# A change to a kernel

A Trainium2 kernel in raw Bass. Each change is traced through the code before it is run; then its result is given, and at the end why.

## The inputs

From the reference program:

~~~python
D_MODEL = 2048
BATCH = 1
SEQ = 256
DEPTH = 1
DEC_BATCH = 8
DEC_SEQ = 1
PAST_LEN = 2048
PAGE_SIZE = 128
POOL_WIDTH = D_MODEL // 2
POOL_WINDOWS = (2, 4, 8, 16)
N_POOL_GROUPS = len(POOL_WINDOWS)
POOL_GROUP = POOL_WIDTH // N_POOL_GROUPS
POOL_HIST = max(POOL_WINDOWS) - 1
CONV_WIDTH = D_MODEL // 2
CONV_K = 3
CONV_HIST = CONV_K - 1
D_FF = 4 * D_MODEL
IN_WIDTH = POOL_WIDTH + 3 * CONV_WIDTH + 2 * D_MODEL
N_ADA = 6
ALPHA = (2 * DEPTH) ** 0.25
BETA = (8 * DEPTH) ** -0.25
LN_EPS = 1e-5
kernel_name = "gated_pool_shortconv_deepnorm_adaln_step"
_drawn_inputs = setup_inputs
def setup_inputs(seed: int = 0) -> dict:
    key = jax.random.key(seed)
    ks = jax.random.split(key, 32)
    f32 = jnp.float32
    def nrm(k, shape, s):
        return jax.random.normal(k, shape, f32) * s
    d = {}
    d["x_prompt"] = nrm(ks[0], (BATCH, SEQ, D_MODEL), 1.0)
    d["x_sample"] = nrm(ks[1], (DEC_BATCH, DEC_SEQ, D_MODEL), 1.0)
    d["state_pool"] = nrm(ks[2], (DEPTH, DEC_BATCH, POOL_HIST, POOL_WIDTH), 1.0)
    d["state_conv"] = nrm(ks[3], (DEPTH, DEC_BATCH, CONV_HIST, CONV_WIDTH), 1.0)
    d["c_prompt"] = nrm(ks[4], (BATCH, D_MODEL), 1.0)
    d["c_sample"] = nrm(ks[5], (DEC_BATCH, D_MODEL), 1.0)
    d["w_ada"] = nrm(ks[6], (DEPTH, D_MODEL, N_ADA * D_MODEL), 0.3 * D_MODEL ** -0.5)
    d["b_ada"] = nrm(ks[7], (DEPTH, N_ADA * D_MODEL), 0.02)
    d["w_in"] = nrm(ks[8], (DEPTH, D_MODEL, IN_WIDTH), D_MODEL ** -0.5)
    d["pool_grp_w"] = nrm(ks[9], (DEPTH, N_POOL_GROUPS, POOL_GROUP, POOL_GROUP), POOL_GROUP ** -0.5)
    d["pool_scale"] = 1.0 + nrm(ks[10], (DEPTH, POOL_WIDTH), 0.1)
    d["conv_w"] = nrm(ks[11], (DEPTH, CONV_K, CONV_WIDTH), CONV_K ** -0.5)
    d["w_pool_up"] = nrm(ks[12], (DEPTH, POOL_WIDTH, D_MODEL), POOL_WIDTH ** -0.5)
    d["w_conv_up"] = nrm(ks[13], (DEPTH, CONV_WIDTH, D_MODEL), CONV_WIDTH ** -0.5)
    d["w_o"] = nrm(ks[14], (DEPTH, D_MODEL, D_MODEL), BETA * D_MODEL ** -0.5)
    d["ln1_g"] = 1.0 + nrm(ks[15], (DEPTH, D_MODEL), 0.05)
    d["ln1_b"] = nrm(ks[16], (DEPTH, D_MODEL), 0.02)
    d["w_ff1"] = nrm(ks[17], (DEPTH, D_MODEL, D_FF), D_MODEL ** -0.5)
    d["b_ff1"] = nrm(ks[18], (DEPTH, D_FF), 0.02)
    d["w_ff2"] = nrm(ks[19], (DEPTH, D_FF, D_MODEL), BETA * D_FF ** -0.5)
    d["b_ff2"] = nrm(ks[20], (DEPTH, D_MODEL), 0.02)
    d["ln2_g"] = 1.0 + nrm(ks[21], (DEPTH, D_MODEL), 0.05)
    d["ln2_b"] = nrm(ks[22], (DEPTH, D_MODEL), 0.02)
    return d
def setup_inputs(seed=0):
    import zlib
    import numpy as np
    out = dict(_drawn_inputs(seed))
    spreads = {}
    factors = {'pool_scale': 7.652, 'ln1_b': 2.88, 'b_ff1': 8.0, 'b_ff2': 8.0, 'ln2_b': 2.831}
    for name, (base, spread) in spreads.items():
        noise = np.random.default_rng([zlib.crc32(name.encode()), seed]).standard_normal(out[name].shape)
        drawn = base * np.exp(spread * noise) if base else spread * noise
        out[name] = __import__('jax').numpy.asarray(drawn.astype(out[name].dtype))
    for name, factor in factors.items():
        out[name] = (out[name] * factor).astype(out[name].dtype)
    return out
~~~

## The kernel

This version passes the check below. Parts that the changes do not touch are left out, as marked.

~~~python
from contextlib import ExitStack
import concourse.bass as bass
from concourse import mybir
F32 = mybir.dt.float32
F32R = mybir.dt.float32r
ALU = mybir.AluOpType
ACT = mybir.ActivationFunctionType
ds = bass.ds
P = 128
D = 2048
PROMPT = 256
NS = 8
TOK = PROMPT + NS
SEQS = 1 + NS
# ... lines 15 to 23 left out
KC = 4
UC = 512
MT = UC // P
US = KC * UC
RAW = 4
HL = 2
BANKS = 4
AR = 2
ADA_UNITS = D // P // KC
# ... lines 33 to 35 left out
HW = 2 * UC
# ... lines 37 to 49 left out
GROUP = 3
# ... lines 51 to 56 left out
V_BADA, V_BFF2, V_G2 = 128, 224, 240
V_B2 = 256
V_ALL = 272
# ... lines 60 to 62 left out
X_FIRST = 2
V_PS, S_PS = 192, 336
SH1, SC1, GA1, SH2, SC2, GA2 = (NT * i for i in range(6))
LATE_TILES = (GA1 + 4, SC2 + 4, SC2 + 8, GA2)
MIX_TILES = (SH2 + 4, SC2 + 12)
C_AT = (GROUP - 1) * SEQS
# ... lines 69 to 73 left out
C_ID, C_SEL = 0, 128
C_FIX = C_SEL + GROUP * SEQS
C_HIST = C_FIX + 64
C_ALL = C_HIST + 4 * NS
POOL_HI, POOL_LO, WIN, CONV_HI, MIX_LO = 0, 8, 16, 16, 24
Z, XC, BC, CC = 0, 8, 16, 24
MIX_HI, H_LO = 16, 16
V_AT = 32
def build_layer(nc, a, o):
    with ExitStack() as ctx:
        def sb(name, shape, dt=F32):
            return ctx.enter_context(nc.sbuf_tensor(name, shape, dt))
# ... lines 86 to 89 left out
        def sem(name):
            return ctx.enter_context(nc.semaphore(name))
        raw = sb("raw", [P, RAW, US])
        w_hi = sb("w_hi", [P, HL, US], F32R)
# ... lines 94 to 97 left out
        X = sb("X", [P, NT, TOK])
        at_u = here()
        Uf = sb("Uf", [P, 2 * NT, TOK])
        U = overlay("U", [P, 2 * NT, TOK], F32R, at_u)
# ... lines 102 to 105 left out
        PB = sb("PB", [P, 2 * NT, TOK])
        H = overlay("H", [P, 2 * NT, TOK], F32R, at_p)
# ... lines 108 to 110 left out
        vec = sb("vec", [P, V_ALL])
        ada = sb("ada", [P, 6 * NT, SEQS])
        c_t = sb("c_t", [P, NT, C_AT + 32])
        at_row = here()
        ada_row = sb("ada_row", [P, UC])
        cst = sb("cst", [P, C_ALL])
# ... lines 117 to 128 left out
        first_ada = [[eight_tiles(PB, 8 * u) for u in range(ADA_UNITS)],
# ... lines 130 to 147 left out
        early_sum, last_sum, off_sq, guess, var = (Uf[:, 16 + i, :] for i in range(5))
        banks = ctx.enter_context(nc.psum_tensor("main", [P, BANKS, 512], F32))
        bank = [banks[:, i, :] for i in range(BANKS)]
        ps_ada = ctx.enter_context(nc.psum_tensor("ps_ada", [P, 512], F32))
        ps_adat = ctx.enter_context(nc.psum_tensor("ps_adat", [P, 512], F32))
        ps_a = ctx.enter_context(nc.psum_tensor("ps_a", [P, 512], F32))
        ps_b = ctx.enter_context(nc.psum_tensor("ps_b", [P, 512], F32))
        raw_landed = [sem(f"raw_landed{i}") for i in range(RAW)]
        ada_landed = [sem(f"ada_landed{i}") for i in range(AR)]
        first_landed = [sem(f"first_landed{i}") for i in range(2 * ADA_UNITS)]
        gap_landed = [sem(f"gap_landed{i}") for i in range(GAP_ADA)]
        c_landed, x_landed, rest_landed, vec_landed, hist_landed = (
            sem("c_landed"), sem("x_landed"), sem("rest_landed"), sem("vec_landed"), sem("hist_landed"))
# ... lines 161 to 166 stand in the diff
        psum_free = sem("psum_free")
        ada_used = sem("ada_used")
        row_copied = sem("row_copied")
        adat_ready = sem("adat_ready")
        ada_ready = sem("ada_ready")
        c_t_psum, c_t_ready = sem("c_t_psum"), sem("c_t_ready")
        vec_psum, vec_ready = sem("vec_psum"), sem("vec_ready")
        hist_psum, hist_copied, hist_ready = sem("hist_psum"), sem("hist_copied"), sem("hist_ready")
        more_vec_landed, more_x_landed = sem("more_vec_landed"), sem("more_x_landed")
        x_psum, x_ready = sem("x_psum"), sem("x_ready")
        zeroed = sem("zeroed")
        u_ready = sem("u_ready")
        z_ready, proj_ready = sem("z_ready"), sem("proj_ready")
        state_psum, state_staged = sem("state_psum"), sem("state_staged")
        gates_ready, sig_ready, x_scaled = sem("gates_ready"), sem("sig_ready"), sem("x_scaled")
        pooled_ready, yp_ready, yc_ready, mixed_ready = (
            sem("pooled_ready"), sem("yp_ready"), sem("yc_ready"), sem("mixed_ready"))
        avg_ready, ln_in, ln_mean, ln_d, ln_sq, ln_sums, ln_moment, ln_var, ln_std, ln_norm = (
            sem("avg_ready"), sem("ln_in"), sem("ln_mean"), sem("ln_d"), sem("ln_sq"), sem("ln_sums"),
            sem("ln_moment"), sem("ln_var"), sem("ln_std"), sem("ln_norm"))
        u2_coef, u2_hi_ready, u2_ready, res_ready, sum_zeroed = (
            sem("u2_coef"), sem("u2_hi_ready"), sem("u2_ready"), sem("res_ready"), sem("sum_zeroed"))
        r_ready, h_hi_ready, h_ready = sem("r_ready"), sem("h_hi_ready"), sem("h_ready")
        y_tiles, y_psum, y_by_act, y_by_dve = sem("y_tiles"), sem("y_psum"), sem("y_by_act"), sem("y_by_dve")
        mask_ready, rows_landed, rows_ready = sem("mask_ready"), sem("rows_landed"), sem("rows_ready")
        off_ready, off_parts, off_rows, std_part, std_rows = (
            sem("off_ready"), sem("off_parts"), sem("off_rows"), sem("std_part"), sem("std_rows"))
        col_psum, col_ready, std_inv = sem("col_psum"), sem("col_ready"), sem("std_inv")
        ys_ready, ys_psum, ys_copied = sem("ys_ready"), sem("ys_psum"), sem("ys_copied")
        state_out, stage_out, y_out = sem("state_out"), sem("stage_out"), sem("y_out")
        more_vec = G[:, 0:2, :]
        def vector_rows(name):
            src = a[name][0]
            return (src.rearrange("k (r n) -> (k r) n", n=P) if len(src.shape) == 2
                    else src.rearrange("(r n) -> r n", n=P))
        def rows(w):
            return w.rearrange("(u c p) n -> u p c n", c=KC, p=P)
        w_ada, w_in, w_pu, w_cu, w_o, w_ff1, w_ff2 = (
            rows(a[n][0]) for n in ("w_ada", "w_in", "w_pool_up", "w_conv_up", "w_o", "w_ff1", "w_ff2"))
        w_grp = a["pool_grp_w"][0].rearrange("g (c p) n -> g p c n", p=P)
        ada_u = slots
        w_half = a["w_in"][0].rearrange("(h c p) n -> h p c n", c=2, p=P)
        gap_slot = [ada_u[:, 0], ada_u[:, 1], eight_tiles(Uf, 0), eight_tiles(PB, 8),
                    eight_tiles(PB, 16), eight_tiles(PB, 24), eight_tiles(PB, 0)]
# ... lines 211 to 216 stand in the diff
        def wait_y_copied(eng, k):
            if k in by_dve:
                eng.wait_ge(y_by_dve, by_dve.index(k) + 1)
            else:
                eng.wait_ge(y_by_act, by_act.index(k) + 1)
        def landed(n):
            return 16 * (n + 1)
        def slot_free(n):
            return n + 1
        def split_slot_free(n):
            return (n + 1) * MT
        def done(n, m=MT - 1):
# ... lines 229 to 243 left out
        def _(sp):
            def load_main(s, n, src, size=US):
                sp.wait_ge(unit_split, slot_free(n))
                chunks = size // src.shape[-1]
                dst = raw[:, s, 0:size].rearrange("p (c n) -> p c n", c=chunks)
                sp.dma_start(dst, src).then_inc(raw_landed[s], 16)
            def load_ada(b, u, col):
                s = u % AR
                sp.wait_ge(ada_used, slot_free(ADA_UNITS * (b - 2) + u))
                sp.dma_start(ada_u[:, s], w_ada[u][:, :, ds(col, UC)]).then_inc(ada_landed[s], 16)
# ... lines 254 to 256 left out
            def load_first(b, u):
                for h, tile in enumerate((SH1, SC1)):
                    col = (tile + 2 * b) * P
                    sp.dma_start(first_ada[b][u][:, :, h * 2 * P:(h + 1) * 2 * P],
                                 w_ada[u][:, :, col:col + 2 * P]).then_inc(first_landed[ADA_UNITS * b + u], 16)
            def load_in(n):
                if n < 2 * HU:
                    load_main(n % RAW, n, w_half[n // HU][:, :, half_cols(n)])
                else:
                    load_main(n % RAW, n, w_in[0][:, :, n * UC:(n + 1) * UC])
            sp.dma_start(raw[0:SEQS - NS, 3, :], a["c_prompt"]).then_inc(c_landed, 16)
# ... lines 268 to 275 stand in the diff
            sp.dma_start(first[:, :, UC:HW], w_half[0][:, :, UC:HW]).then_inc(raw_landed[0], 16)
            load_in(1)
            load_in(2)
            sp.wait_ge(c_t_psum, 1)
            for u in range(ADA_UNITS - 1):
                load_first(1, u)
                load_in(3 + u)
            load_first(1, ADA_UNITS - 1)
            load_pair(2, 1, (SH1 + 4) * P)
            load_in(6)
            load_in(7)
            for t in range(2):
                sp.dma_start(x_rows[:, t, UC:D], xp[t][:, UC:D]).then_inc(rest_landed, 16)
# ... lines 289 to 323 left out
            def load_gap(k):
                if k in gap_after:
                    sp.wait_ge(ada_used, gap_used(gap_after[k]))
                elif k < 2:
                    sp.wait_ge(ada_used, gap_used(-1))
                elif k < GAP_HELD:
                    sp.wait_ge(part_done, done(U_WO - 1))
                else:
                    sp.wait_ge(part_done, done(U_FF - 1))
                col = (GA2 + 4 + k // ADA_UNITS * 4) * P
                sp.dma_start(gap_slot[k], w_ada[k % ADA_UNITS][:, :, col:col + UC]).then_inc(gap_landed[k], 16)
# ... lines 335 to 361 left out
            sp.wait_ge(ada_used, gap_used(GAP_ADA - 1))
            for i, name in enumerate(("ln2_g", "ln2_b")):
                for r in range(3):
                    sp.dma_start(ada_raw[r:r + 1, i, :], a[name]).then_inc(rows_landed, 16)
# ... lines 366 to 375 left out
            for k, (t, c) in enumerate(y_part):
                cols = slice(c * UC, (c + 1) * UC)
                wait_y_copied(sp, k)
                sp.dma_start(yp[t][:, cols], raw[:, t, cols]).then_inc(y_out, 16)
                if k == 5:
                    sp.wait_ge(ys_copied, 1)
                    sp.dma_start(o["y_sample"].rearrange("s o (t f) -> (s o t) f", f=P),
                                 raw[:, 2, 0:P]).then_inc(y_out, 16)
            sp.wait_ge(y_out, 9 * 16)
# ... lines 385 to 391 stand in the diff
            pool.dma_start(hist[0:NS * HIST, 0:PT * P],
                           a["state_pool"][0].rearrange("s h n -> (s h) n")).then_inc(hist_landed, 16)
            pool.dma_start(hist[0:NS * CH, PT * P:2 * PT * P],
                           a["state_conv"][0].rearrange("s h n -> (s h) n")).then_inc(hist_landed, 16)
            g_tt, g_ts, g_cp = nc.gpsimd.tensor_tensor, nc.gpsimd.tensor_scalar, nc.gpsimd.tensor_copy
            z8 = PB[:, Z:Z + PT, :]
            A8, B8 = Uf[:, POOL_LO:POOL_LO + PT, :], Uf[:, WIN:WIN + PT, :]
            pool.wait_ge(hist_copied, 1)
            hd = hist_conv[:, :, :].rearrange("p t (k s) -> p t k s", k=CH)
            for k in range(CH):
                w = vec[:, V_CONV + PT * k:V_CONV + PT * (k + 1)].unsqueeze(2).to_broadcast([P, PT, NS])
                g_tt(hd[:, :, k], hd[:, :, k], w, ALU.mult)
# ... lines 404 to 416 left out
            for g, s in enumerate(sums):
                two = slice(2 * g, 2 * g + 2)
# ... lines 419 to 429 left out
            g_tt(U[:, POOL_LO:POOL_LO + PT, :], A8, U[:, POOL_HI:POOL_HI + PT, :].bitcast(F32),
                 ALU.subtract).then_inc(pooled_ready, 1)
# ... lines 432 to 436 left out
            for dst, src in ((o["new_pool_prompt"][0][0], zs[0:HIST]),
# ... lines 438 to 440 left out
                pool.dma_start(dst, src[:, 0:PT * P]).then_inc(stage_out, 16)
# ... lines 442 to 448 left out
            pool.wait_ge(ada_ready, G_MIX + 1)
# ... lines 450 to 455 left out
            pool.wait_ge(ada_ready, G_ALL)
# ... lines 457 to 474 left out
            pool.wait_ge(row_copied, G_ALL)
            pool.wait_ge(adat_ready, G_ALL)
            for i in range(AR):
                for c in range(4):
                    cols = slice(c * UC, (c + 1) * UC)
# ... lines 480 to 496 left out
            g_tt(y_rows.rearrange("p (s t) -> p t s", t=NT), g_s,
                 vec[:, V_B2:V_B2 + NT].unsqueeze(2).to_broadcast([P, NT, NS]), ALU.add).then_inc(ys_ready, 1)
        @block.scalar
        def _(act):
            def hi_part(s, nth, n, size=US):
                act.wait_ge(raw_landed[s], landed(nth))
                act.wait_ge(part_done, split_slot_free(n))
                nc.scalar.activation(w_hi[:, s % HL, 0:size], raw[:, s, 0:size], ACT.Copy).then_inc(hi_ready, 1)
            act.dma_start(cst[:, :], a["cst"]).then_inc(c_landed, 16)
            act.dma_start(x_sample, a["x_sample"][:, 0, :]).then_inc(x_landed, 16)
            xp = a["x_prompt"][0].rearrange("(t p) n -> t p n", p=P)
            for t in range(2):
                act.dma_start(x_rows[:, t, 0:X_FIRST * P], xp[t][:, 0:X_FIRST * P]).then_inc(x_landed, 16)
            for at, n, name in VECTORS:
                act.dma_start(ada_row[at % P:at % P + n, 0:P], vector_rows(name)).then_inc(vec_landed, 16)
            def copy_row(g, b):
                if isinstance(b, int) and b < 2:
                    act.wait_ge(first_rows, b + 1)
                else:
                    act.wait_ge(ada_used, (b - 1) * ADA_UNITS + AR)
                if isinstance(b, int) and b == 0:
                    act.wait_ge(vec_psum, 1)
                else:
                    act.wait_ge(adat_ready, g)
                nc.scalar.copy(ada_row[:, :], ps_ada[:, :]).then_inc(row_copied, 1)
            def copy_samples(tiles, src):
                return nc.scalar.copy(X[:, tiles, PROMPT:TOK], src.rearrange("p (t s) -> p t s", s=NS))
            def copy_x(tiles):
                for t in tiles:
                    act.wait_ge(x_psum, t + 1)
                    src = bank[t][:, 0:PROMPT] if t < X_FIRST else x_bank[t % 2][:, 0:PROMPT]
                    if t in (X_FIRST, X_FIRST + 1):
                        src = ps_a[:, (t - X_FIRST) * PROMPT:(t - X_FIRST + 1) * PROMPT]
                    r = nc.scalar.copy(X[:, t, 0:PROMPT], src)
                    if t == 0:
                        r = copy_samples(slice(0, X_FIRST), bank[0][:, PROMPT:PROMPT + X_FIRST * NS])
# ... lines 533 to 554 stand in the diff
                hi_part((n + 1) % RAW, (n + 1) // RAW, n + 1)
                if n == 1:
                    copy_x(range(X_FIRST, KC))
                if n == 3:
                    act.wait_ge(hist_psum, 1)
                    nc.scalar.copy(vec[:, 0:P], ps_b[:, V_PS:V_PS + P])
                    nc.scalar.copy(vec[:, V_B2:V_ALL], ps_b[:, V_PS + P:V_PS + P + NT])
                    nc.scalar.copy(hist_sum[:, :, :], ps_b[:, 0:PT * NS].rearrange("p (t s) -> p t s", t=PT))
                    nc.scalar.copy(hist_conv[:, :, :].rearrange("p t (k s) -> p t k s", k=CH),
                                   ps_b[:, PT * NS:PT * NS * 3].rearrange("p (t s k) -> p t k s", t=PT, k=CH)
                                   ).then_inc(hist_copied, 1)
# ... lines 566 to 572 stand in the diff
                    copy_row(2, 3)
            with act.Fori(1, 3) as q:
                with act.Fori(0, 2) as h:
                    for e in range(2):
                        b = act.snap(q * 4 + h * 2 + e)
                        n0 = act.snap(q * 16 + h * 8 + 4 * e)
                        for j in range(4):
                            if j == 3 and e == 1:
                                copy_row(q * 2 + h + 1, b)
                            hi_part((j + 1) % RAW, b + (j + 1) // 4, n0 + (j + 1))
            act.wait_ge(u_ready, 5)
            nc.scalar.mul(X[:, :, :], X[:, :, :], ALPHA).then_inc(x_scaled, 1)
# ... lines 585 to 602 left out
            for rows_, stage in ((slice(0, HIST + NS), zs), (slice(V_AT, V_AT + CH + NS), vs)):
                nc.scalar.copy(stage[rows_, 0:512], ps_a[rows_, :]).then_inc(state_staged, 1)
                nc.scalar.copy(stage[rows_, 512:1024], ps_b[rows_, :]).then_inc(state_staged, 1)
# ... lines 606 to 626 left out
            def last_squares(l):
                act.wait_ge(u2_coef, 1)
                nc.scalar.activation(hist_sum[:, 0, 0:1], ones[:, 0:1], ACT.Sqrt)
                for t in range(NT - MT, NT):
                    act.wait_ge(ln_d, LN_D * l + 3 + t - (NT - MT) + 1)
# ... lines 632 to 634 left out
            def scale_y(t):
                nc.scalar.activation(X[:, t, 0:PROMPT], G[:, t, 0:PROMPT], ACT.Identity,
                                     scale=vec[:, V_G2 + t:V_G2 + t + 1]).then_inc(y_tiles, 1)
# ... lines 638 to 643 left out
            def std(l):
                if l:
# ... lines 646 to 648 left out
                    nc.scalar.activation(off_t, off[0:3, 0:PROMPT], ACT.Identity, scale=stat_nl).then_inc(off_parts, 1)
# ... lines 650 to 658 left out
            def scale_u2(t):
                nc.scalar.activation(Uf[:, t + t // 4 * 4 + 4, 0:PROMPT], G[:, t, 0:PROMPT], ACT.Identity,
                                     bias=ada[:, SH2 + t, 0:1], scale=ada[:, SC2 + t, 0:1])
# ... lines 662 to 707 left out
            nc.scalar.activation(std_t, rstd[0:3, 0:PROMPT], ACT.Identity,
                                 scale=cst[0:3, C_ID + 2:C_ID + 3]).then_inc(std_part, 1)
            act.wait_ge(col_ready, 1)
            for k in by_act:
                t, c = y_part[k]
                act.wait_ge(y_psum, k + 1)
                nc.scalar.activation(raw[:, t, c * UC:(c + 1) * UC], y_bank[k], ACT.Identity,
                                     scale=rcol[:, t:t + 1]).then_inc(y_by_act, 1)
                if k == 4:
                    act.wait_ge(ys_psum, 1)
                    nc.scalar.copy(raw[:, 2, 0:P], bank[0][:, 0:P]).then_inc(ys_copied, 1)
        @block.vector
        def _(dve):
            tt, ts, stt, cp = (nc.vector.tensor_tensor, nc.vector.tensor_scalar,
                               nc.vector.scalar_tensor_tensor, nc.vector.tensor_copy)
            def lo_part(s, n, size=US):
                dve.wait_ge(hi_ready, n + 1)
                tt(w_lo[:, s % HL, 0:size], raw[:, s, 0:size], w_hi[:, s % HL, 0:size].bitcast(F32),
                   ALU.subtract).then_inc(unit_split, 1)
            def take_ada(g, *tiles):
                dve.wait_ge(adat_ready, g + 1)
                w = len(tiles) * SEQS
                src = ps_adat[:, :].rearrange("p (t g s) -> p t s g", t=MT, g=KC)
# ... lines 731 to 735 left out
                for tile in tiles:
                    bias = vec[:, ds(tile + V_BADA, MT)].unsqueeze(2).to_broadcast([P, MT, SEQS])
                    r = tt(ada[:, ds(tile, MT), :], ada[:, ds(tile, MT), :], bias, ALU.add)
                r.then_inc(ada_ready, 1)
# ... lines 740 to 757 left out
            def split_u(q):
                hi4, lo4 = ds(q * 8, KC), ds(q * 8 + KC, KC)
                split(U[:, hi4, :], U[:, lo4, :], Uf[:, lo4, :]).then_inc(u_ready, 1)
# ... lines 761 to 764 left out
            cp(c_t[:, :, C_AT:C_AT + SEQS], ps_adat[:, 0:NT * SEQS].rearrange("p (t s) -> p t s", t=NT)).then_inc(c_t_ready, 1)
# ... lines 766 to 769 left out
            tt(mask[:, 0:1], mask[:, 0:1], unit_row[1], ALU.subtract)
            tt(mask[:, 1:2], mask[:, 1:2], unit_row[2], ALU.subtract)
            ts(mask[:, 3:4], unit_row[2], -1.0, None, ALU.mult)
            dve.drain()
            ts(mask[:, 2:3], mask[:, 1:2], -1.0, None, ALU.mult).then_inc(mask_ready, 1)
            dve.wait_ge(vec_psum, 1)
            cp(vec[:, P:2 * P], ps_a[:, 0:P]).then_inc(vec_ready, 1)
            dve.drain()
            for t in (SC1, SC2):
                v = vec[:, V_BADA + t:V_BADA + t + NT]
                ts(v, v, 1.0, None, ALU.add)
# ... lines 781 to 787 stand in the diff
                    cols = slice(p * 2 * P, (p + 1) * 2 * P)
                    lo, r, hi = (w.rearrange("p (c n) -> p c n", c=2)[:, :, cols]
                                 for w in (w_lo[:, n % HL, :], raw[:, n % RAW, :], w_hi[:, n % HL, :]))
                else:
                    cols = slice(p * P, (p + 1) * P)
                    lo, r, hi = (w.rearrange("p (c n) -> p c n", c=KC)[:, :, cols]
                                 for w in (w_lo[:, n % HL, :], raw[:, n % RAW, :], w_hi[:, n % HL, :]))
# ... lines 795 to 827 stand in the diff
                    src = banks[:, p % 2 * 2:p % 2 * 2 + 2, 0:TOK]
                    dve.wait_ge(part_done, done(n, p))
                    if n < HU:
                        cp(dst, src).then_inc(psum_free, 1)
                    else:
                        tt(dst, src, dst, ALU.add).then_inc(psum_free, 1)
                    if p == 0:
                        lo_piece(n, PAIRS - 1)
# ... lines 836 to 842 stand in the diff
                    dve.wait_ge(hist_ready, 1)
                    dve.drain().then_inc(z_ready, 1)
                if at == 8:
                    dve.drain()
                    tt(v, v, y, ALU.mult)
                    dve.drain()
                if at == 9:
                    for t in range(PT):
                        w = V_CONV + 2 * PT + t
                        ts(y[:, t, :], v[:, t, :], vec[:, w:w + 1], None, ALU.mult)
# ... lines 853 to 869 left out
                if at == 14:
                    dve.drain()
                    tt(H[:, XC:XC + PT, :], y, U[:, CONV_HI:CONV_HI + PT, :].bitcast(F32),
                       ALU.subtract).then_inc(yc_ready, 1)
            def in_block(q, i, steady=True):
                for j in range(4):
                    last = not steady and i == 3 and j == 3
                    lo_part((j + 1) % RAW, q * 16 + 4 * i + j + 1, GW if last else US)
                    for m in range(MT):
# ... lines 879 to 881 left out
                        tt(dst, bank[m][:, 0:TOK], dst, ALU.add).then_inc(psum_free, 1)
# ... lines 883 to 894 left out
            dve.wait_ge(x_ready, NT)
            def first_tiles(n, tiles):
                for m in tiles:
                    dve.wait_ge(part_done, done(n, m))
                    cp(G[:, 4 * n + m - 32, :], bank[m][:, 0:TOK]).then_inc(psum_free, 1)
# ... lines 900 to 917 left out
            for g in range(4):
                dve.wait_ge(part_done, done(U_GRP + g))
                for m in range(2):
                    t = 2 * g + m
                    ts(Uf[:, POOL_LO + t, :], bank[t % BANKS][:, 0:TOK], vec[:, V_PSCALE + t:V_PSCALE + t + 1],
                       None, ALU.mult).then_inc(psum_free, 1)
# ... lines 924 to 931 left out
            def up_block(n):
# ... lines 933 to 941 left out
                lo = Mf[:, ds(n * 4, MT), :]
# ... lines 943 to 1059 left out
            def lo_u2(c, t, n):
                dve.wait_ge(u2_hi_ready, c)
                hi = t + t // KC * KC
# ... lines 1063 to 1090 left out
            def ff_quarter(q, first=False, last=False):
                for i in range(4):
                    for j in range(4):
                        if j == 2:
                            for m in range(MT):
                                t = 4 * i + m
                                dve.wait_ge(part_done, done(q * 32 + U_FF + 4 * i + 3, m))
                                bias = vec[:, ds(q * 16 + V_BFF1 + t, 1)]
# ... lines 1099 to 1133 left out
            stt(off_r, off_hi.bitcast(F32), stat_nd, off_t, ALU.mult, ALU.add).then_inc(off_rows, 1)
# ... lines 1135 to 1139 left out
            stt(std_r, std_hi.bitcast(F32), stat_d, std_t, ALU.mult, ALU.add).then_inc(std_rows, 1)
            dve.wait_ge(col_psum, 1)
            nc.vector.reciprocal(rcol[:, :], ps_ada[:, 0:2]).then_inc(col_ready, 1)
            dve.drain()
            for k in by_dve:
                t, c = y_part[k]
                dve.wait_ge(y_psum, k + 1)
                ts(raw[:, t, c * UC:(c + 1) * UC], y_bank[k], rcol[:, t:t + 1], None, ALU.mult).then_inc(y_by_dve, 1)
        @block.tensor
        def _(pe):
            mm = nc.tensor.matmul
            def three(out, w, x_hi, x_lo, start, stop):
                wh, wl = w
                mm(out, wh, x_hi, start=start, stop=False)
                mm(out, wh, x_lo, start=False, stop=False)
                return mm(out, wl, x_hi, start=False, stop=stop)
            def w_of(s, c, m, width=UC):
                cols = slice(c * width + m * P, c * width + (m + 1) * P)
                return w_hi[:, s, cols], w_lo[:, s, cols]
# ... lines 1159 to 1171 left out
            def four_chunks(u, w, at=C_AT, first=True, last=True):
                for j in range(KC):
                    r = mm(ps_ada[32 * j:32 * j + 32, :], c_t[:, KC * u + j, ds(at, 32)], w[:, j, :],
                           start=first and u == 0, stop=last and u == ADA_UNITS - 1)
                return r
            def hist_sums():
                pe.wait_ge(hist_landed, 2 * 16)
                for t in range(PT):
                    g = C_HIST + NS * (t // 2)
                    mm(ps_b[:, NS * t:NS * (t + 1)], hist[0:NS * HIST, t * P:(t + 1) * P],
                       cst[0:NS * HIST, g:g + NS], start=True, stop=True)
            def hist_turn():
                for t in range(PT):
                    c0 = PT * NS + NS * CH * t
# ... lines 1186 to 1211 stand in the diff
                if u == 0 and first:
                    pe.wait_ge(row_copied, g)
                four_chunks(u, ada_u[:, u % AR], at, first, last).then_inc(ada_used, 1)
            def ada_pair(b, j, g, at, first, last):
                if j % AR == 0:
                    for u in range(j, j + AR):
                        ada_unit(b, u, g, at, first, last)
            def ada_turn(g, blocks=1):
                pe.wait_ge(row_copied, g + 1)
                if not (isinstance(g, int) and g == 0):
                    pe.wait_ge(ada_ready, g)
                for m in range(MT):
                    row = ada_row[:, m * P:(m + 1) * P]
                    if blocks > 1:
                        r = nc.tensor.transpose(ps_adat[:, m * P:(m + 1) * P], row, ident)
                    else:
                        r = mm(ps_adat[:, SEQS * m:SEQS * (m + 1)], row, cst[:, C_SEL:C_SEL + SEQS],
                               start=True, stop=True)
                r.then_inc(adat_ready, 1)
            pe.sem_inc(part_done, HL * MT)
# ... lines 1232 to 1237 left out
            def turn_x(tiles):
                for t in tiles:
                    if t >= KC + 2:
                        pe.wait_ge(x_ready, t - 1)
                    b = bank[t] if t < X_FIRST else x_bank[t % 2]
                    if t in (X_FIRST, X_FIRST + 1):
                        b = ps_a[:, (t - X_FIRST) * PROMPT:(t - X_FIRST + 1) * PROMPT]
                    for k in range(2):
                        r = nc.tensor.transpose(b[:, k * P:(k + 1) * P], x_rows[:, k, t * P:(t + 1) * P], ident)
                    r.then_inc(x_psum, 1)
            def warm(count):
                for k in range(count):
                    nc.tensor.transpose(bank[3][:, 0:P], ident, ident)
            def turn_samples(tiles, dst):
# ... lines 1252 to 1270 stand in the diff
            turn_x(range(X_FIRST, KC))
            warm(12)
            for n in range(2 * HU):
                if n == 3:
                    pe.wait_ge(x_ready, KC)
                    pe.wait_ge(more_vec_landed, len(MORE_VECTORS) * 16)
                    nc.tensor.transpose(ps_b[:, V_PS:V_PS + P], more_vec[:, 0, 0:P], ident)
# ... lines 1278 to 1288 stand in the diff
                    b, j = divmod(n - HU + 1, 4)
                    ada_pair(b + 2, j, 2, SEQS * (b + 1), b == 0, b == 1)
                if n == 2 * HU - 1:
                    ada_turn(2, 2)
                half_unit(n)
                if n == HU:
                    pe.wait_ge(rest_landed, 2 * 16)
                    pe.wait_ge(x_ready, KC)
# ... lines 1297 to 1310 left out
            with pe.Fori(1, 3) as q:
                with pe.Fori(0, 2) as h:
                    for e in range(2):
                        for j in range(4):
                            ada_pair(q * 4 + h * 2 + e, j, q * 2 + h + 1, SEQS * (e + 1), e == 0, e == 1)
                            pe.wait_ge(u_ready, q + 2)
                            in_unit(q, h * 2 + e, j)
                    ada_turn(q * 2 + h + 1, 2)
            pe.wait_ge(u_ready, 5)
# ... lines 1320 to 1326 left out
            for g in range(4):
                pe.wait_ge(unit_split, split_done(U_GRP + g))
                for m in range(2):
# ... lines 1330 to 1335 left out
                    r.then_inc(part_done, MT // 2)
            pe.wait_ge(proj_ready, 1)
            for t in range(PT):
                b, cols = (ps_a, ps_b)[t // 4], slice(t % 4 * P, t % 4 * P + P)
# ... lines 1340 to 1342 left out
            def up_block(n, with_ada=True):
                for j in range(4):
# ... lines 1345 to 1347 left out
                    hi, lo = (((U, POOL_HI + k), (U, POOL_LO + k)), ((U, CONV_HI + k), (H, XC + k)))[j // 2]
# ... lines 1349 to 1357 left out
            def pe_early_mean(l):
                pe.wait_ge(ln_in, 2 * l + 1)
                mm(ps_a[:, 0:TOK], ones, early_sum, start=True, stop=True).then_inc(ln_mean, 1)
# ... lines 1361 to 1517 left out
~~~

## The check

Each version is built for the chip and then run in the instruction-level simulator with its race detector on. The run must end, and the outputs must be finite and agree with the reference within bounds. A version can fail by a data race, a semaphore race, a deadlock, NaN or inf, wrong values, a read of memory that it has not written, or a refusal by the build. The simulator fills memory that was never written with NaN and refuses most reads of bytes that still belong to an earlier tile. The race detector takes semaphore waits and drains, with what follows from them, as order. Queue order serves between TensorE's matmuls and transposes, except in the row-tile case below; on another engine it does not order a compute instruction's write after an earlier compute instruction's read, whatever the distance. It also counts as data races, when nothing orders them, two engines on one PSUM bank and 32-partition quadrant, reads included; two matmuls from different row tiles of one tiling mode into one bank and quadrant; and two Pool instructions in which different Q7 cores both read or both write the same 16 partitions, the cores being counted from each operand's start partition. A wait on an engine's compute instruction covers its earlier compute instructions. Most reads of SBUF or PSUM bytes last written under another tensor's name are refused, padding included.

## Change 1, to the kernel above

~~~diff
--- before.py
+++ after.py
@@ -161,6 +161,10 @@
         hi_ready = sem("hi_ready")
         half_landed, half_hi, lo_pieces = sem("half_landed"), sem("half_hi"), sem("lo_pieces")
         u_samples, u_hi_ready = sem("u_samples"), sem("u_hi_ready")
+        scale_landed = [sem(f"scale_landed{i}") for i in range(ADA_UNITS)]
+        scale_rows, scale_copied, scale_turned = sem("scale_rows"), sem("scale_copied"), sem("scale_turned")
+        scale_ready, u_scaled, u_shifted, u_tile = (
+            sem("scale_ready"), sem("u_scaled"), sem("u_shifted"), sem("u_tile"))
         unit_split = sem("unit_split")
         first_rows = sem("first_rows")
         part_done = sem("part_done")
@@ -211,6 +215,7 @@
         gap_slot += [gap_slot[k] for k in (0, 1, 3, 4, 5)]
         gap_after = {7: 0, 8: 1, 9: 3, 10: 4, 11: 5}
         x_bank = [ps_a, ps_b]
+        ps_scale = bank[2]
         y_bank = bank + [ps_a[:, :], ps_adat[:, :], ps_b[:, :], ps_ada[:, :]]
         y_part = [(0, 0), (1, 0), (0, 1), (1, 1), (0, 2), (1, 2), (0, 3), (1, 3)]
         by_act, by_dve = [0, 2, 4, 6], [1, 3, 5, 7]
@@ -268,8 +273,10 @@
             sp.dma_start(raw[SEQS - NS:SEQS, 3, :], a["c_sample"]).then_inc(c_landed, 16)
             xp = a["x_prompt"][0].rearrange("(t p) n -> t p n", p=P)
             first = raw[:, 0, :].rearrange("p (c n) -> p c n", c=2)
-            for u in range(ADA_UNITS):
-                load_first(0, u)
+            for h, tile, landing in ((1, SC1, scale_landed), (0, SH1, first_landed)):
+                for u in range(ADA_UNITS):
+                    sp.dma_start(first_ada[0][u][:, :, h * 2 * P:(h + 1) * 2 * P],
+                                 w_ada[u][:, :, tile * P:(tile + 2) * P]).then_inc(landing[u], 16)
             sp.dma_start(first[:, :, 0:UC], w_half[0][:, :, 0:UC]).then_inc(half_landed, 16)
             for t in range(2):
                 sp.dma_start(x_rows[:, t, X_FIRST * P:UC], xp[t][:, X_FIRST * P:UC]).then_inc(more_x_landed, 16)
@@ -385,7 +392,7 @@
         @block.gpsimd
         def _(pool):
             nc.gpsimd.memset(c_t[:, :, :], 0.0).then_inc(zeroed, 1)
-            pool.wait_ge(first_landed[ADA_UNITS - 1], 2 * 16)
+            pool.wait_ge(first_landed[ADA_UNITS - 1], 16)
             for at, n, name in MORE_VECTORS:
                 pool.dma_start(more_vec[at % (2 * P) % P:at % (2 * P) % P + n, at // (2 * P), 0:P],
                                vector_rows(name)).then_inc(more_vec_landed, 16)
@@ -533,22 +540,45 @@
                     if t == X_FIRST:
                         r = copy_samples(slice(X_FIRST, NT), ps_b[:, S_PS:S_PS + (NT - X_FIRST) * NS])
                     r.then_inc(x_ready, 1)
-            def half_u(h):
-                act.wait_ge(ada_ready, h + 1)
-                for t in (2 * h, 2 * h + 1):
+            def second_u():
+                act.wait_ge(ada_ready, 2)
+                for t in (2, 3):
                     nc.scalar.activation(Uf[:, KC + t, 0:PROMPT], X[:, t, 0:PROMPT], ACT.Identity,
                                          bias=ada[:, SH1 + t, 0:1], scale=ada[:, SC1 + t, 0:1])
                 act.drain()
-                act.wait_ge(u_samples, h + 1)
-                nc.scalar.copy(U[:, 2 * h:2 * h + 2, :], Uf[:, KC + 2 * h:KC + 2 * h + 2, :]).then_inc(u_hi_ready, 1)
+                act.wait_ge(u_samples, 2)
+                nc.scalar.copy(U[:, 2:4, :], Uf[:, KC + 2:KC + 4, :]).then_inc(u_hi_ready, 1)
+            def copy_scale_row():
+                act.wait_ge(scale_rows, 1)
+                act.wait_ge(vec_psum, 1)
+                nc.scalar.copy(ada_row[:, 2 * P:UC], ps_scale[:, 2 * P:UC]).then_inc(scale_copied, 1)
+            def scale_first_u():
+                act.wait_ge(scale_ready, 1)
+                for t in range(2):
+                    nc.scalar.activation(Uf[:, KC + t, 0:PROMPT], X[:, t, 0:PROMPT], ACT.Identity,
+                                         scale=ada[:, SC1 + t, 0:1]).then_inc(u_scaled, 1)
+            def copy_shift_row():
+                act.wait_ge(first_rows, 1)
+                nc.scalar.copy(ada_row[:, 0:2 * P], ps_ada[:, 0:2 * P]).then_inc(row_copied, 1)
+            def first_hi(p):
+                hi, r = (w[:, 0, :].rearrange("p (c n) -> p c n", c=2)[:, :, p * 2 * P:(p + 1) * 2 * P]
+                         for w in (w_hi, raw))
+                nc.scalar.activation(hi, r, ACT.Copy).then_inc(half_hi, 1)
+            def first_u(t):
+                act.wait_ge(u_shifted, t + 1)
+                nc.scalar.copy(U[:, t, :], Uf[:, KC + t, :]).then_inc(u_hi_ready, 1)
             def half_of(w, h):
                 return w[:, 0, :].rearrange("p (c n) -> p c n", c=2)[:, :, h * UC:(h + 1) * UC]
             copy_x(range(X_FIRST))
-            copy_row(0, 0)
+            copy_scale_row()
+            scale_first_u()
+            copy_shift_row()
             act.wait_ge(half_landed, 16)
             act.wait_ge(part_done, split_slot_free(0))
-            nc.scalar.activation(half_of(w_hi, 0), half_of(raw, 0), ACT.Copy).then_inc(half_hi, 1)
-            half_u(0)
+            first_hi(0)
+            first_u(0)
+            first_hi(1)
+            first_u(1)
             act.wait_ge(raw_landed[0], landed(0))
             nc.scalar.activation(half_of(w_hi, 1), half_of(raw, 1), ACT.Copy).then_inc(hi_ready, 1)
             for n in range(N_IN):
@@ -566,7 +596,7 @@
                 if n == 5:
                     copy_row(1, 1)
                 if n == 6:
-                    half_u(1)
+                    second_u()
                 if 8 <= n < 14:
                     copy_x((2 * n - 12, 2 * n - 11))
                 if n == 12:
@@ -781,7 +811,7 @@
             dve.drain()
             def lo_piece(n, p):
                 if n == 0 and p < 2:
-                    dve.wait_ge(half_hi, 1)
+                    dve.wait_ge(half_hi, p + 1)
                 else:
                     dve.wait_ge(hi_ready, n + 1)
                 if n < 2 * HU:
@@ -795,33 +825,57 @@
                 tt(lo, r, hi.bitcast(F32), ALU.subtract).then_inc(lo_pieces, 1)
                 if p == PAIRS - 1:
                     dve.drain().then_inc(unit_split, 1)
-            def take_half(h):
-                dve.wait_ge(adat_ready, h + 1)
-                src = ps_adat[:, 0:MT * SEQS].rearrange("p (t s) -> p t s", t=MT)
-                for k, tile in enumerate((SH1 + 2 * h, SC1 + 2 * h)):
-                    bias = vec[:, V_BADA + tile:V_BADA + tile + 2].unsqueeze(2).to_broadcast([P, 2, SEQS])
-                    r = tt(ada[:, tile:tile + 2, :], src[:, 2 * k:2 * k + 2, :], bias, ALU.add)
-                r.then_inc(ada_ready, 1)
-                dve.drain()
-                dve.wait_ge(x_ready, X_FIRST * (h + 1))
-                x2 = slice(2 * h, 2 * h + 2)
-                s2 = Uf[:, KC + 2 * h:KC + 2 * h + 2, PROMPT:TOK]
-                tt(s2, X[:, x2, PROMPT:TOK], ada[:, SC1 + 2 * h:SC1 + 2 * h + 2, 1:SEQS], ALU.mult)
-                dve.drain()
-                tt(s2, s2, ada[:, SH1 + 2 * h:SH1 + 2 * h + 2, 1:SEQS], ALU.add).then_inc(u_samples, 1)
-            def lo_half_u(h):
-                dve.wait_ge(u_hi_ready, h + 1)
-                lo = slice(KC + 2 * h, KC + 2 * h + 2)
-                tt(U[:, lo, :], Uf[:, lo, :], U[:, 2 * h:2 * h + 2, :].bitcast(F32), ALU.subtract).then_inc(u_ready, 1)
+            two = ps_adat[:, 0:MT * SEQS].rearrange("p (t s) -> p t s", t=MT)
+            def take_two(tile, k):
+                bias = vec[:, V_BADA + tile:V_BADA + tile + 2].unsqueeze(2).to_broadcast([P, 2, SEQS])
+                return tt(ada[:, tile:tile + 2, :], two[:, 2 * k:2 * k + 2, :], bias, ALU.add)
+            def scale_samples(t):
+                return tt(Uf[:, KC + t:KC + t + 2, PROMPT:TOK], X[:, t:t + 2, PROMPT:TOK],
+                          ada[:, SC1 + t:SC1 + t + 2, 1:SEQS], ALU.mult)
+            def shift_samples(t):
+                s2 = Uf[:, KC + t:KC + t + 2, PROMPT:TOK]
+                return tt(s2, s2, ada[:, SH1 + t:SH1 + t + 2, 1:SEQS], ALU.add)
+            def take_second():
+                dve.wait_ge(adat_ready, 2)
+                take_two(SH1 + 2, 0)
+                take_two(SC1 + 2, 1).then_inc(ada_ready, 1)
+                dve.drain()
+                dve.wait_ge(x_ready, 2 * X_FIRST)
+                scale_samples(2)
+                dve.drain()
+                shift_samples(2).then_inc(u_samples, 1)
+            def take_first_scale():
+                dve.wait_ge(scale_turned, 1)
+                take_two(SC1, 1).then_inc(scale_ready, 1)
+                dve.drain()
+                scale_samples(0)
+            def take_first_shift():
+                dve.wait_ge(adat_ready, 1)
+                take_two(SH1, 0).then_inc(ada_ready, 1)
+                dve.drain()
+                shift_samples(0).then_inc(u_samples, 1)
+                for t in range(2):
+                    dve.wait_ge(u_scaled, t + 1)
+                    u = Uf[:, KC + t, 0:PROMPT]
+                    ts(u, u, ada[:, SH1 + t, 0:1], None, ALU.add).then_inc(u_shifted, 1)
+            def lo_first_u(t):
+                dve.wait_ge(u_hi_ready, t + 1)
+                return tt(U[:, KC + t, :], Uf[:, KC + t, :], U[:, t, :].bitcast(F32), ALU.subtract)
+            def lo_second_u():
+                dve.wait_ge(u_hi_ready, 3)
+                tt(U[:, KC + 2:KC + 4, :], Uf[:, KC + 2:KC + 4, :], U[:, 2:4, :].bitcast(F32),
+                   ALU.subtract).then_inc(u_ready, 1)
             dve.wait_ge(x_ready, X_FIRST)
+            take_first_scale()
+            take_first_shift()
             lo_piece(0, 0)
+            lo_first_u(0).then_inc(u_tile, 1)
+            lo_first_u(1).then_inc(u_ready, 1)
             lo_piece(0, 1)
-            take_half(0)
-            lo_half_u(0)
             lo_piece(0, 2)
             def half_block(n):
                 if n == HU - 1:
-                    take_half(1)
+                    take_second()
                 for p in range(PAIRS):
                     t = n % HU * 8 + 2 * p
                     dst = PB[:, t:t + 2, :] if t < 32 else G[:, t - 32:t - 30, :]
@@ -836,7 +890,7 @@
                     else:
                         lo_piece(n + 1, p - 1)
                     if n == HU - 1 and p == 1:
-                        lo_half_u(1)
+                        lo_second_u()
             def conv_step(at):
                 v, y = PB[:, CC:CC + PT, :], PB[:, XC:XC + PT, :]
                 if at == 3:
@@ -1186,26 +1240,54 @@
                     r = nc.tensor.transpose(ps_b[:, c0:c0 + NS * CH], hist[0:NS * CH, (PT + t) * P:(PT + t + 1) * P],
                                             ident[0:NS * CH, 0:NS * CH])
                 r.then_inc(hist_psum, 1)
-            def first_unit(b, u):
-                if b and u == 0:
-                    pe.wait_ge(row_copied, b)
-                pe.wait_ge(first_landed[ADA_UNITS * b + u], 2 * 16)
-                r = four_chunks(u, first_ada[b][u])
+            def first_half_unit(u, h):
+                if h:
+                    pe.wait_ge(scale_landed[u], 16)
+                else:
+                    pe.wait_ge(first_landed[u], 16)
+                cols = slice(h * 2 * P, (h + 1) * 2 * P)
+                for j in range(KC):
+                    out = ps_scale if h else ps_ada
+                    r = mm(out[32 * j:32 * j + 32, cols], c_t[:, KC * u + j, C_AT:C_AT + 32],
+                           first_ada[0][u][:, j, cols], start=u == 0, stop=u == ADA_UNITS - 1)
+                if u == ADA_UNITS - 1:
+                    r.then_inc(scale_rows if h else first_rows, 1)
+            def first_turn(h):
+                if h:
+                    pe.wait_ge(scale_copied, 1)
+                else:
+                    pe.wait_ge(row_copied, 1)
+                for m in (2 * h, 2 * h + 1):
+                    r = mm(ps_adat[:, SEQS * m:SEQS * (m + 1)], ada_row[:, m * P:(m + 1) * P],
+                           cst[:, C_SEL:C_SEL + SEQS], start=True, stop=True)
+                r.then_inc(scale_turned if h else adat_ready, 1)
+            def second_unit(u):
+                if u == 0:
+                    pe.wait_ge(row_copied, 1)
+                pe.wait_ge(first_landed[ADA_UNITS + u], 2 * 16)
+                r = four_chunks(u, first_ada[1][u])
                 if u == ADA_UNITS - 1:
                     r.then_inc(first_rows, 1)
-                elif b and u < AR:
+                elif u < AR:
                     r.then_inc(ada_used, 1)
             def half_unit(n):
                 h = n // HU
-                pe.wait_ge(u_ready, h + 1)
+                if n == 0:
+                    pe.wait_ge(u_tile, 1)
+                else:
+                    pe.wait_ge(u_ready, h + 1)
                 for p in range(PAIRS):
                     pe.wait_ge(lo_pieces, PAIRS * n + p + 1)
                     if PAIRS * n + p >= 2:
                         pe.wait_ge(psum_free, pair_free(PAIRS * n + p))
-                    for e in range(2):
-                        for c in range(2):
-                            r = three(bank[p % 2 * 2 + e][:, 0:TOK], w_of(n % HL, c, 2 * p + e, HW), U[:, 2 * h + c, :],
-                                      U[:, KC + 2 * h + c, :], c == 0, c == 1)
+                    order = [(e, c) for e in range(2) for c in range(2)]
+                    if n == 0 and p == 0:
+                        order = [(e, c) for c in range(2) for e in range(2)]
+                    for k, (e, c) in enumerate(order):
+                        if n == 0 and p == 0 and k == 2:
+                            pe.wait_ge(u_ready, 1)
+                        r = three(bank[p % 2 * 2 + e][:, 0:TOK], w_of(n % HL, c, 2 * p + e, HW), U[:, 2 * h + c, :],
+                                  U[:, KC + 2 * h + c, :], c == 0, c == 1)
                     r.then_inc(part_done, 1)
             def ada_unit(b, u, g, at, first, last):
                 pe.wait_ge(ada_landed[u % AR], ((b - 2) * 2 + u // AR + 1) * 16)
@@ -1252,19 +1334,24 @@
                 for t in tiles:
                     c0 = NS * (t - tiles[0])
                     nc.tensor.transpose(dst[:, c0:c0 + NS], x_sample[:, t * P:(t + 1) * P], ident[0:NS, 0:NS])
-            first_unit(0, 0)
+            first_half_unit(0, 1)
+            first_half_unit(1, 1)
             pe.wait_ge(x_landed, 3 * 16)
             turn_samples(range(X_FIRST), bank[0][:, PROMPT:TOK + NS])
             turn_x(range(X_FIRST))
             pe.wait_ge(vec_landed, len(VECTORS) * 16)
             nc.tensor.transpose(ps_a[:, 0:P], ada_row[:, 0:P], ident).then_inc(vec_psum, 1)
-            first_unit(0, 1)
+            first_half_unit(2, 1)
+            first_half_unit(3, 1)
+            first_half_unit(0, 0)
+            first_turn(1)
+            first_half_unit(1, 0)
             warm(6)
-            first_unit(0, 2)
+            first_half_unit(2, 0)
             warm(6)
-            first_unit(0, 3)
+            first_half_unit(3, 0)
             warm(5)
-            ada_turn(0)
+            first_turn(0)
             pe.wait_ge(more_x_landed, 2 * 16)
             pe.wait_ge(vec_ready, 1)
             turn_samples(range(X_FIRST, NT), ps_b[:, S_PS:512])
@@ -1278,11 +1365,11 @@
                     nc.tensor.transpose(ps_b[:, V_PS + P:V_PS + P + NT], more_vec[0:NT, 1, 0:P], ident[0:NT, 0:NT])
                     hist_sums()
                     hist_turn()
-                    first_unit(1, 0)
-                    first_unit(1, 1)
+                    second_unit(0)
+                    second_unit(1)
                 if n == 5:
-                    first_unit(1, 2)
-                    first_unit(1, 3)
+                    second_unit(2)
+                    second_unit(3)
                 if n == HU - 1:
                     ada_turn(1)
                 if n >= HU - 1 and n % 2 == 0:
~~~

### Trace

1. Hunks in order.
- Semaphores: `scale_landed[0..3]`, `scale_rows`, `scale_copied`, `scale_turned`, `scale_ready`, `u_scaled`, `u_shifted`, `u_tile`.
- `ps_scale = bank[2]`.
- SP: the first ada block is loaded as SC1 halves, then SH1 halves.
- Pool: the wait on `first_landed[3]` falls from 32 to 16.
- ACT: `copy_row(0, 0)`, the single activation that raised `half_hi`, and `half_u` are split into scale row, scale, shift row, `first_hi(p)`, `first_u(t)` and `second_u`.
- DVE: `half_hi` is waited at p+1; `take_half` and `lo_half_u` are split, and `take_first_scale` and `take_first_shift` are called ahead of `lo_piece(0, 0)`.
- PE: `first_unit(0, u)` becomes `first_half_unit(u, h)`, `ada_turn(0)` becomes `first_turn(1)` and `first_turn(0)`, block 1 uses `second_unit`, and `half_unit(0)` reorders its first pair.

2. Loads. `ADA_UNITS` is 2048/128/4 = 4. Each `scale_landed[u]` gets one DMA of 16, each `first_landed[0..3]` one of 16, and `first_landed[4..7]` still get two from `load_first(1, u)`. PE waits 16, 16 and 32 respectively, and Pool waits 16 on index 3, so every wait is a full count. The columns match: h=1 goes to 256:512 from SC1 and h=0 to 0:256 from SH1.

3. Bank 2. PE writes `ps_scale[32j:32j+32, 256:512]` for u = 0..3. Does anything else touch bank 2 in between? `turn_x(range(2))` and the first samples use banks 0 and 1, the vector transpose uses `ps_a`, and `warm` uses bank 3. The Trainium skill says `first_mm` clears one bank over the quadrants written, so the four column tiles start their own quadrants and nothing clears them afterwards. ACT reads after `scale_rows` (on the last matmul of unit 3), and PE next writes bank 2 at `half_unit(0)` p=1. PE is by then behind `u_tile`, which follows ACT's `u_hi_ready`, later in ACT order than the copy. That access is ordered.

4. `ps_ada`. Unit (0,0) starts columns 0:256, then `first_turn(1)` writes `ps_adat`, then units 1..3 accumulate. No foreign start falls in the `ps_ada` bank. `copy_shift_row` waits `first_rows` ≥ 1, set by (3,0). PE's next write there is `second_unit(0)`, behind `row_copied` ≥ 1.

5. `ada_row`. Vector rows sit in columns 0:128 until PE's transpose gives `vec_psum`. `copy_scale_row` waits `vec_psum` and writes 256:512; `copy_shift_row`, later on ACT, writes 0:256 under the same earlier wait. `first_turn(1)` reads m = 2, 3 after `scale_copied`; `first_turn(0)` reads m = 0, 1 after `row_copied`. `copy_row(1, 1)` overwrites everything only after `adat_ready` ≥ 1, which follows both turns on PE.

6. Can PE write `ps_adat` in `first_turn(0)` while DVE reads it in `take_first_scale`? That would be a bank conflict, since DVE reads columns 18:36 of the same bank. `first_turn(0)` waits `row_copied` ≥ 1, which comes from `copy_shift_row`. ACT reaches that only after `act.wait_ge(scale_ready, 1)`, and `scale_ready` sits on the DVE instruction that reads `ps_adat`. The read is therefore complete, and `start=True` there does not destroy the scale data already taken. The shift read waits `adat_ready` ≥ 1; the following PE write, `ada_turn(1)`, waits `ada_ready` ≥ 1.

7. Scale inputs. DVE's bias `vec` was written, raised by 1.0 for SC1, and drained. ACT reads `X[:, t, 0:PROMPT]`, which ACT itself wrote without a drain; is this ordered? DVE waits `x_ready` ≥ 2 before `take_first_scale`, and ACT waits `scale_ready` from it, so a semaphore path runs from the writes to the reads.

8. Uf by hand, t=0: ACT writes `Uf[:, 4, 0:256]`, `u_scaled` = 1. DVE `scale_samples(0)` writes columns 256:264, disjoint from it, after a drain that covers `ada`. `take_two(SH1, 0)` and the next drain precede `shift_samples(0)`, so its read-modify-write is ordered, as is the scalar operand `ada[:, SH1 + t, 0:1]`. DVE then adds the shift after `u_scaled` ≥ 1 and sets `u_shifted` = 1. ACT copies all 264 columns to `U[:, 0, :]`; the wait covers DVE's earlier sample write. t=1 repeats this at tile 5 with counts 2.

9. Low part. `lo_first_u(t)` waits `u_hi_ready` ≥ t+1, reads `Uf[:, 4+t]` under the name Uf that last wrote it and `U[:, t]` under U, then writes `U[:, 4+t]`. ACT's read of the same bytes is finished by that wait, and DVE's own earlier writes are ordered through `u_shifted` and ACT. No bytes are read under the wrong name.

10. Weights. `first_hi(p)` covers columns 256p:256p+256 of both chunks in slot 0, after the full first-half landing. `lo_piece(0, p)` waits `half_hi` ≥ p+1, and pieces 2 and 3 wait `hi_ready`. PE's p-th pair uses m = 2p, 2p+1, the same columns, behind `lo_pieces` ≥ p+1.

11. PE order in the first pair: (e,c) = (0,0), (1,0), wait `u_ready` ≥ 1, (0,1), (1,1). The c=0 products use tiles 0 and 4, proven by `u_tile`; c=1 uses 1 and 5, proven by `u_ready`. Two open groups lie in banks 0 and 1, so neither start clears the other. `part_done` is on the last matmul.

12. Progress. PE to `first_turn(1)` needs `scale_copied`; ACT needs `x_psum`, `scale_rows` and `vec_psum`, all earlier on PE. DVE then gives `scale_ready`, ACT scales and waits `first_rows`, PE turns on `row_copied`, and DVE takes the shift. ACT's first_hi(0), first_u(0), first_hi(1), first_u(1) need from DVE only `u_shifted`, already given before DVE waits `half_hi`. DVE's `lo_first_u(1)` needs `u_hi_ready` 2, which needs nothing further from DVE. No cycle.

13. Later counts. `u_hi_ready` is 2, then `second_u` makes 3, and `lo_second_u` waits 3. `u_samples` is 1 then 2, `ada_ready` 1 then 2, `u_ready` 1 then 2, `first_rows` 1 then 2, as `second_u`, `half_unit`, `ada_turn(1)` and `copy_row(1, 1)` expect. `second_unit` keeps `ada_used` at two increments. A middle trip, `half_unit(HU)`, waits `u_ready` ≥ 2, given by `lo_second_u` in block HU-1.

14. Legality. `ts` with a `[P, 1]` operand and ACT Identity with only a scale AP both occur elsewhere in the kernel. Each DVE `take_two` has one PSUM tensor input. The 11 added semaphores join roughly 120 visible ones, under the skill's 256. The name `two` is local to the vector block; whether an unshown line rebinds it before `take_second` cannot be seen.

15. Values. The shift is now added in a separate rounding from the scale, a last-bit fp32 difference. Nothing found fails. The riskiest access is `first_turn(0)` writing `ps_adat` near DVE's scale read, closed by `act.wait_ge(scale_ready, 1)` ahead of `copy_shift_row`. The forecast is a pass.

Verdict before the run: it passes the check (chance of passing: 88 in 100).

### Result

The version passed the check. It also gave the right result on a Trainium2 chip.

## Why change 1 passed

A near version failed with a data race:

~~~text
PsumBankConflict: PSUM bank conflict (core 0): Activation READ(ps_ada) and the earlier PE WRITE(ps_ada) both use PSUM bank 4, partitions 0-31, and nothing orders them: the earlier instruction is PE instruction #40 and engine Activation is only synchronized with PE instructions through #39.
Prior Instruction I-4400 :  PE Matmult wait:S[first_landed0]>=16 out=[dt.float32@ps_ada_set:[[512, 32], [1, 256]]] in=[dt.float32@PB_set:[[8448, 128], [1, 256]], dt.float32@c_t_set+18:[[800, 128], [1, 32]]] start_tensor_calc=True stop_tensor_calc=False tile_size=(128, 32) tile_position=(0, 0) 
[cut]
~~~

From that version to this one:

~~~diff
--- before.py
+++ after.py
@@ -216,4 +216,5 @@
         gap_after = {7: 0, 8: 1, 9: 3, 10: 4, 11: 5}
         x_bank = [ps_a, ps_b]
+        ps_scale = bank[2]
         y_bank = bank + [ps_a[:, :], ps_adat[:, :], ps_b[:, :], ps_ada[:, :]]
         y_part = [(0, 0), (1, 0), (0, 1), (1, 1), (0, 2), (1, 2), (0, 3), (1, 3)]
@@ -551,5 +552,5 @@
                 act.wait_ge(scale_rows, 1)
                 act.wait_ge(vec_psum, 1)
-                nc.scalar.copy(ada_row[:, 2 * P:UC], ps_ada[:, 2 * P:UC]).then_inc(scale_copied, 1)
+                nc.scalar.copy(ada_row[:, 2 * P:UC], ps_scale[:, 2 * P:UC]).then_inc(scale_copied, 1)
             def scale_first_u():
                 act.wait_ge(scale_ready, 1)
@@ -1247,5 +1248,6 @@
                 cols = slice(h * 2 * P, (h + 1) * 2 * P)
                 for j in range(KC):
-                    r = mm(ps_ada[32 * j:32 * j + 32, cols], c_t[:, KC * u + j, C_AT:C_AT + 32],
+                    out = ps_scale if h else ps_ada
+                    r = mm(out[32 * j:32 * j + 32, cols], c_t[:, KC * u + j, C_AT:C_AT + 32],
                            first_ada[0][u][:, j, cols], start=u == 0, stop=u == ADA_UNITS - 1)
                 if u == ADA_UNITS - 1:
~~~

The easiest place to break was the scale row. `scale_rows` fires on the last matmul of `first_half_unit(3, 1)`, and PE goes straight on to `first_half_unit(0, 0)`, which needs only `first_landed[0]`. ACT's `copy_scale_row` can read at that moment.

In the near version both used `ps_ada`: columns 256:512 read, columns 0:256 written. The diff shows the columns, and the message agrees. Its PE instruction #40 waits `first_landed0` at 16, writes 256 columns of partitions 0-31 and has `tile_position=(0, 0)`; ACT is ordered only through #39. The ACT instruction is not printed, but it is likely `nc.scalar.copy(ada_row[:, 2 * P:UC], ps_ada[:, 2 * P:UC])`. The rule is in the message and on the Trainium skill's PSUM page: two engines may not use one bank and quadrant at once, even at disjoint columns.

`ps_scale = bank[2]` removes the shared bank. From the end of `first_half_unit(3, 1)` until `half_unit(0)` reaches p=1, PE touches only banks 0, 1 and 3 of `banks`. Before that, PE waits `u_tile`, which follows DVE's wait on `u_hi_ready`, which ACT raises after its copy. For the shift half, PE next writes `ps_ada` in `second_unit(0)`, behind `row_copied`.

The trace in hindsight. The forecast was right. Step 3 decided it: the scale half sits in bank 2, no other PE write comes there before `half_unit(0)`, and that write is ordered behind ACT's copy. Step 4 closes the other half.

Step 14 is false where 11 semaphores "join roughly 120 visible ones": the printed declarations give 108 before the change, with 12 for `gap_landed`, so 119 after it, still under 256.

The riskiest access in step 15 is `ps_adat`, a real hazard closed by `scale_ready`, but not the one the near version met. Step 14's doubt about `two` rests on left-out lines; the pass settles it for this build.

To carry over. When one accumulation is split into two halves that are read at different times, check whether TensorE starts the second half in the same PSUM bank and quadrant while another engine still reads the first; disjoint columns do not help, so use another bank or a wait.
